# A change to a kernel

A Trainium2 kernel in raw Bass. Each change is traced through the code before it is run; then its result is given, and at the end why.

## The inputs

From the reference program:

~~~python
D_MODEL = 1024
BATCH = 1
SEQ = 2048
DEPTH = 1
DEC_BATCH = 8
DEC_SEQ = 16
PAST_LEN = 1024
CHUNK = 64
HEAD_DIM = 64
N_HEADS_A = 8
N_HEADS_B = 8
WIDTH_A = N_HEADS_A * HEAD_DIM
WIDTH_B = N_HEADS_B * HEAD_DIM
MIX_WIDTH = WIDTH_A + WIDTH_B
Q_BLOCK = 128
LEFT_CHUNKS = 8
LEFT_REACH = LEFT_CHUNKS * CHUNK
BAND = LEFT_REACH + CHUNK
REL_CLIP = 128
D_FF = -(-(8 * D_MODEL) // (3 * 256)) * 256
D_IN = 3 * WIDTH_A + N_HEADS_A + 3 * WIDTH_B
EPS = 1e-6
SCALE = HEAD_DIM ** -0.5
kernel_name = "hymba_fox_chunkband_stream_encoder"
_drawn_inputs = setup_inputs
def setup_inputs(seed: int = 0) -> dict:
    key = jax.random.key(seed)
    ks = jax.random.split(key, 20)
    nrm = jax.random.normal
    f32 = jnp.float32
    b_len = min(LEFT_REACH, PAST_LEN)
    gain = lambda k, n: 1.0 + 0.05 * nrm(k, (DEPTH, n), f32)
    return {
        "x_prompt": nrm(ks[0], (BATCH, SEQ, D_MODEL), f32),
        "x_sample": nrm(ks[1], (DEC_BATCH, DEC_SEQ, D_MODEL), f32),
        "cache_a_k": nrm(ks[2], (DEPTH, DEC_BATCH, PAST_LEN, N_HEADS_A, HEAD_DIM), f32),
        "cache_a_v": nrm(ks[3], (DEPTH, DEC_BATCH, PAST_LEN, N_HEADS_A, HEAD_DIM), f32),
        "cache_a_logf": jax.nn.log_sigmoid(4.0 + nrm(ks[4], (DEPTH, DEC_BATCH, PAST_LEN, N_HEADS_A), f32)),
        "cache_b_k": nrm(ks[5], (DEPTH, DEC_BATCH, b_len, N_HEADS_B, HEAD_DIM), f32),
        "cache_b_v": nrm(ks[6], (DEPTH, DEC_BATCH, b_len, N_HEADS_B, HEAD_DIM), f32),
        "norm_mix_pre": gain(ks[7], D_MODEL),
        "w_in": nrm(ks[8], (DEPTH, D_MODEL, D_IN), f32) * D_MODEL ** -0.5,
        "b_forget": 4.0 + 0.5 * nrm(ks[9], (DEPTH, N_HEADS_A), f32),
        "rel_bias": 0.1 * nrm(ks[10], (DEPTH, N_HEADS_B, 2 * REL_CLIP + 1), f32),
        "gain_out_a": gain(ks[11], WIDTH_A),
        "gain_out_b": gain(ks[12], WIDTH_B),
        "w_out": nrm(ks[13], (DEPTH, MIX_WIDTH, D_MODEL), f32) * MIX_WIDTH ** -0.5,
        "norm_mix_post": gain(ks[14], D_MODEL),
        "norm_ffn_pre": gain(ks[15], D_MODEL),
        "w_gate": nrm(ks[16], (DEPTH, D_MODEL, D_FF), f32) * D_MODEL ** -0.5,
        "w_up": nrm(ks[17], (DEPTH, D_MODEL, D_FF), f32) * D_MODEL ** -0.5,
        "w_down": nrm(ks[18], (DEPTH, D_FF, D_MODEL), f32) * D_FF ** -0.5,
        "norm_ffn_post": gain(ks[19], D_MODEL),
    }
def setup_inputs(seed=0):
    import zlib
    import numpy as np
    out = dict(_drawn_inputs(seed))
    spreads = {}
    factors = {}
    for name, (base, spread) in spreads.items():
        noise = np.random.default_rng([zlib.crc32(name.encode()), seed]).standard_normal(out[name].shape)
        drawn = base * np.exp(spread * noise) if base else spread * noise
        out[name] = __import__('jax').numpy.asarray(drawn.astype(out[name].dtype))
    for name, factor in factors.items():
        out[name] = (out[name] * factor).astype(out[name].dtype)
    return out
~~~

## The kernel

This version passes the check below. Parts that the changes do not touch are left out, as marked.

~~~python
import concourse.bass as bass
from concourse import mybir
from contextlib import ExitStack
F32 = mybir.dt.float32
F32R = mybir.dt.float32r
ALU = mybir.AluOpType
ACT = mybir.ActivationFunctionType
AX = mybir.AxisListType
ds = bass.ds
P = 128
D = 1024
KD = D // P
SEQ = 2048
NB, NQ = 8, 16
# ... lines 15 to 20 left out
NJ = FF // P
# ... lines 22 to 28 left out
class Mem:
    def __init__(self, nc, ctx, tag, keep):
        self.nc, self.ctx, self.tag, self.keep, self.sems = nc, ctx, tag, keep, []
    def sb(self, name, shape, dt=F32):
        return self.ctx.enter_context(self.nc.sbuf_tensor(f"{self.tag}_{name}", shape, dt))
    def ps(self, name, shape):
        return self.ctx.enter_context(self.nc.psum_tensor(f"{self.tag}_{name}", shape, F32))
    def sem(self, name):
        s = self.keep.enter_context(self.nc.semaphore(f"{self.tag}_{name}"))
        self.sems.append(s)
        return s
# ... lines 40 to 48 left out
def norm_inputs(nc, t, xhi, xlo, keep):
    with ExitStack() as ctx:
# ... lines 51 to 60 left out
        s_x = [m.sem(f"s_x{u}") for u in range(2)]
        s_gain, s_ones, s_sq, s_acc, s_tot, s_var, s_std, s_rstd, s_xn, s_hi, s_lo = (
            m.sem(n) for n in ("gain", "ones", "sq", "acc", "tot", "var", "std", "rstd", "xn", "hi", "lo"))
        with nc.Block() as block:
            @block.sync
            def _(sp):
                sp.dma_start(gain[:], t["g_pre"]).then_inc(s_gain, 16)
                for b, (t0, w) in enumerate(TBLK):
                    if b >= 2:
                        sp.wait_ge(s_lo, b - 1)
                    sp.dma_start(x[b % 2][:, :, :w], t["xT"][:, :, t0:t0 + w]).then_inc(s_x[b % 2], 16)
                sp.wait_ge(s_lo, len(TBLK))
            @block.scalar
            def _(act):
                for b, (t0, w) in enumerate(TBLK):
# ... lines 76 to 83 left out
                    for k in range(KD):
                        act.wait_ge(s_xn, b * KD + k + 1)
                        last = nc.scalar.activation(xhi[:, k, t0:t0 + w], x[b % 2][:, k, :w], ACT.Copy)
                        last.then_inc(s_hi, 1)
            @block.gpsimd
            def _(pool):
                for b, (t0, w) in enumerate(TBLK):
                    for k in range(KD):
# ... lines 92 to 97 left out
                        else:
                            pool.wait_ge(s_acc, n)
                            nc.gpsimd.tensor_tensor(acc[:, :w], acc[:, :w], sq[n % 2][:, :w], ALU.add).then_inc(s_acc, 1)
# ... lines 101 to 109 left out
            def _(dve):
                nc.vector.memset(ones[:], 1.0).then_inc(s_ones, 1)
                dve.wait_ge(s_gain, 16)
                for b, (t0, w) in enumerate(TBLK):
                    dve.wait_ge(s_tot, b + 1)
                    nc.vector.tensor_scalar(var[:, :w], tot[:, :w], 1.0 / D, EPS, ALU.mult, ALU.add).then_inc(s_var, 1)
                    dve.wait_ge(s_std, b + 1)
                    nc.vector.reciprocal(rstd[:, :w], var[:, :w]).then_inc(s_rstd, 1)
# ... lines 118 to 121 left out
                    for k in range(KD):
                        dve.wait_ge(s_hi, b * KD + k + 1)
                        last = nc.vector.tensor_tensor(xlo[:, k, t0:t0 + w], x[b % 2][:, k, :w], f32(xhi[:, k, t0:t0 + w]),
                                                       ALU.subtract)
                    last.then_inc(s_lo, 1)
# ... lines 127 to 130 left out
def after(eng, sem, value):
    if not isinstance(value, int) or value > 0:
        eng.wait_ge(sem, value)
# ... lines 134 to 139 left out
def project_in(nc, t, xhi, xlo, keep):
# ... lines 141 to 143 left out
    with ExitStack() as ctx:
# ... lines 145 to 154 left out
        pv = [m.ps(f"pv{u}", [P, 512]) for u in range(2)]
        s_raw = [m.sem(f"raw{u}") for u in range(2)]
        s_zs = [m.sem(f"z_stored{u}") for u in range(NBK)]
        s_vs = [m.sem(f"v_stored{u}") for u in range(2)]
        s_wf, s_hi, s_lo, s_z, s_ze, s_v, s_ve = (m.sem(n) for n in ("wf", "hi", "lo", "z", "ze", "v", "ve"))
# ... lines 160 to 164 left out
        with nc.Block() as block:
            @block.sync
            def _(sp):
                sp.dma_start(wf[:], t["w_f"]).then_inc(s_wf, 16)
                for s in range(NS):
                    if s >= 2:
                        sp.wait_ge(s_lo, s - 1 + 1)
                    sp.dma_start(raw[s % 2][:], t["w_slab"][s]).then_inc(s_raw[s % 2], 16)
            @block.gpsimd
            def _(pool):
                pool.wait_ge(s_wf, 16)
                nc.gpsimd.tensor_copy(wfh[:], wf[:]).then_inc(s_hi, 1)
                for s in range(NS):
# ... lines 178 to 180 left out
                    nc.gpsimd.tensor_copy(hi[s % 2][:], raw[s % 2][:]).then_inc(s_hi, 1)
            @block.vector
            def _(dve):
                dve.wait_ge(s_hi, 1)
                nc.vector.tensor_tensor(wfl[:], wf[:], f32(wfh[:]), ALU.subtract).then_inc(s_lo, 1)
                for s in range(NS):
                    dve.wait_ge(s_hi, s + 2)
                    if s >= 2:
                        slab_done(dve, s - 2)
                    nc.vector.tensor_tensor(lo[s % 2][:], raw[s % 2][:], f32(hi[s % 2][:]), ALU.subtract).then_inc(s_lo, 1)
            @block.tensor
            def _(pe):
                def z_pair(i):
                    for u in range(2):
                        pe.wait_ge(s_lo, 2 * i + u + 2)
# ... lines 196 to 202 left out
                def v_slab(s, u):
                    pe.wait_ge(s_lo, s + NZ + 2)
                    for c in range(NT):
                        n = s * NT + c
                        after(pe, s_ve, n - 1)
                        three(nc, pv[n % 2][:, :CW], KD,
# ... lines 209 to 213 left out
                pe.wait_ge(s_lo, 1)
# ... lines 215 to 220 left out
            def _(act):
# ... lines 222 to 232 left out
                for s in range(NV):
                    for c in range(NT):
# ... lines 235 to 237 left out
                        nc.scalar.activation(vo[n % 2][:], pv[n % 2][:, :CW], ACT.Copy).then_inc(s_ve, 1)
# ... lines 239 to 250 left out
def forget(nc, t, keep, neg_c):
    L = PAST_A + NQ
    with ExitStack() as ctx:
# ... lines 254 to 264 left out
        s_in, s_sm, s_lf, s_out, s_st = (m.sem(n) for n in ("in", "sm", "lf", "out", "st"))
        s_act = m.sem("act")
        with nc.Block() as block:
# ... lines 268 to 283 left out
            def _(act):
                act.wait_ge(s_st, 2)
                nc.scalar.activation(e[:], e[:], ACT.Exp).then_inc(s_act, 1)
# ... lines 287 to 289 left out
            def _(dve):
# ... lines 291 to 296 left out
                step(nc.vector.tensor_scalar(z[:], z[:], bf[:, 0:1], None, ALU.add))
                step(nc.vector.scalar_tensor_tensor(e[:], z[:], -1.0, z[:], ALU.mult, ALU.min))
                dve.wait_ge(s_act, 1)
                step(nc.vector.tensor_scalar(w[:], e[:], 1.0, None, ALU.add))
                step(nc.vector.tensor_scalar(d[:], w[:], -1.0, -1.0, ALU.add, ALU.mult))
                step(nc.vector.tensor_tensor(d[:], d[:], e[:], ALU.add))
                dve.wait_ge(s_act, 2)
                step(nc.vector.reciprocal(w[:], w[:]))
                step(nc.vector.tensor_tensor(d[:], d[:], w[:], ALU.mult))
                step(nc.vector.tensor_tensor(lf[:], lf[:], d[:], ALU.add))
                step(nc.vector.tensor_scalar(z[:], z[:], 0.0, None, ALU.min))
                step(nc.vector.tensor_tensor(lf[:], z[:], lf[:], ALU.subtract))
                step(nc.vector.tensor_tensor_scan(cp[:], lf[:, 0:SEQ], lf[:, 0:SEQ], 0.0, ALU.add, ALU.bypass))
                step(nc.vector.tensor_scalar(ncp[:], cp[:], -1.0, None, ALU.mult))
                dve.wait_ge(s_sm, 16 * NB)
                step(nc.vector.tensor_tensor_scan(css[:], cs[:], cs[:], 0.0, ALU.add, ALU.bypass))
                step(nc.vector.tensor_scalar(css[:], css[:], -1.0, None, ALU.mult))
def band_tables(nc, t, keep, brel):
    EXT = 3 * P
    with ExitStack() as ctx:
        m = Mem(nc, ctx, "tab", keep)
        rb = m.sb("rb", [H, 2 * CLIP + 1])
        ext = m.sb("ext", [H, EXT])
        far = m.sb("far", [P, H])
        s_in, s_ext, s_sk, s_far, s_near, s_wide, s_cut = (m.sem(n) for n in (
            "rel_in", "extended", "skewed", "far_in", "near_in", "far_spread", "cut"))
        with nc.Block() as block:
            @block.sync
            def _(sp):
                sp.dma_start(rb[:], t["rel_bias"]).then_inc(s_in, 16)
                rbd = t["rel_bias"]
                sp.dma_start(far[:], bass.AP(rbd.tensor, rbd.offset + 2 * CLIP, [[0, P], [2 * CLIP + 1, H]]),
                             allow_slow_non_contiguous=True).then_inc(s_far, 16)
                sp.wait_ge(s_ext, 2)
                for p in range(0, P, 16):
                    sp.dma_start(t["skew"][:, p:p + 16, :], ext[:, None, :].to_broadcast([H, 16, EXT])).then_inc(s_sk, 16)
                sp.wait_ge(s_sk, 16 * (P // 16))
                sk = t["skew"]
                for h in range(H):
                    walk = bass.AP(sk.tensor, sk.offset + h * P * EXT + P - 1, [[EXT - 1, P], [1, 2 * P]])
                    sp.dma_start(brel[:, h, 3 * P:5 * P], walk).then_inc(s_near, 16)
                sp.wait_ge(s_near, 16 * H)
            @block.vector
            def _(dve):
                dve.wait_ge(s_in, 16)
                nc.vector.tensor_copy(ext[:, 0:P - 1], rb[:, 2 * CLIP:].to_broadcast([H, P - 1])).then_inc(s_ext, 1)
                nc.vector.tensor_copy(ext[:, P - 1:], rb[:][:, ::-1]).then_inc(s_ext, 1)
                dve.wait_ge(s_far, 16)
                nc.vector.tensor_copy(brel[:, :, 0:3 * P], far[:, :, None].to_broadcast([P, H, 3 * P])).then_inc(s_wide, 1)
            @block.gpsimd
            def _(pool):
                pool.wait_ge(s_wide, 1)
                pool.wait_ge(s_near, 16 * H)
                nc.gpsimd.memset(brel[64:128, :, 0:64], NEG).then_inc(s_cut, 1)
                pool.wait_ge(s_cut, 1)
                nc.gpsimd.memset(brel[0:64, :, 4 * P + 64:5 * P], NEG).then_inc(s_cut, 1)
QB = SEQ // P
NPAIR = 2 * H // 2
NJOB = NPAIR * QB
def job_tiles(n):
    p, i = divmod(n, QB)
    first = max(0, i - 4) if p >= NPAIR // 2 else 0
    return list(range(first, i + 1))
def job_groups(n):
    tiles = job_tiles(n)
    k = -(-len(tiles) // 4)
    cut = [len(tiles) * g // k for g in range(k + 1)]
    return [tiles[cut[g]:cut[g + 1]] for g in range(k)]
def counted(sizes):
    out = [0]
    for s in sizes:
        out.append(out[-1] + s)
    return out
def attend_order():
    out = []
    for n in range(-2, NJOB):
        scored = [("score", n + 2, g) for g in range(len(job_groups(n + 2)))] if n + 2 < NJOB else []
        turned = [("turn", n, g) for g in range(len(job_groups(n)))] if n >= 0 else []
        parts = max(len(turned), 1)
        done = 0
        for x in range(parts):
            upto = -(-len(scored) * (x + 1) // parts)
            out += turned[x:x + 1]
            out += scored[done:upto]
            done = upto
    return out
# ... lines 383 to 389 stand in the diff
        return (G // 2 + 1) if dve else 2 * (G + 1) - (G // 2 + 1)
    with ExitStack() as ctx:
        m = Mem(nc, ctx, "att", keep)
        raw = [m.sb(f"raw{u}", [P, 512]) for u in range(NRAW)]
        kh = [m.sb(f"kh{u}", [P, SEQ], F32R) for u in range(2)]
        kl = [m.sb(f"kl{u}", [P, SEQ], F32R) for u in range(2)]
        qh = [m.sb(f"qh{u}", [P, SEQ], F32R) for u in range(2)]
        ql = [m.sb(f"ql{u}", [P, SEQ], F32R) for u in range(2)]
        vv = [m.sb(f"vv{u}", [P, QB, P]) for u in range(2)]
        bb = [m.sb(f"bb{u}", [P, 2, SEQ]) for u in range(2)]
# ... lines 400 to 406 stand in the diff
        eye = m.sb("eye", [P, P])
        ones = m.sb("ones", [P, 2, P])
        negs = m.sb("negs", [P, 2, P])
        below = m.sb("below", [P, 2, P], F32R)
        above = m.sb("above", [P, 2, P], F32R)
        S = [[m.ps(f"s{e}{u}", [P, 512]) for u in range(2)] for e in range(2)]
        pt = [m.ps(f"pt{u}", [P, 512]) for u in range(2)]
        po = [m.ps(f"po{u}", [P, 512]) for u in range(2)]
        s_raw = [m.sem(f"raw{u}") for u in range(NRAW)]
# ... lines 416 to 424 stand in the diff
            return (0, 128 * p) if fox(p) else (2 * GW, 128 * (p - NPAIR // 2))
        def splits_at(n):
            p, i = divmod(n, QB)
            return [8 * (p + 1) + i - 4] if p + 1 < NPAIR and 4 <= i < 12 else []
        def last_of(n, g):
            return g == len(job_groups(n)) - 1
        with nc.Block() as block:
            @block.sync
            def _(sp):
                def load_raw(x):
                    p, c = divmod(x, 8)
                    base, off = rows(p)
                    r0 = base + off + (GW if c < 4 else 0)
                    if x >= NRAW:
                        sp.wait_ge(s_lo, x - NRAW + 1)
                    sp.dma_start(raw[x % NRAW][:], t["zT"][r0:r0 + P, (c % 4) * 512:(c % 4 + 1) * 512]).then_inc(s_raw[x % NRAW], 16)
                def load_v(p):
                    u = p % 2
                    if p >= 2:
                        sp.wait_ge(s_pv, A0[QB * (p - 1)])
                    sp.dma_start(vv[u][:], t["v"][0:SEQ, p * P:(p + 1) * P].rearrange("(a p) c -> p a c", p=P)).then_inc(s_v[u], 16)
                def load_bias(p):
                    u = p % 2
                    if p >= 2:
                        sp.wait_ge(s_bi, 2 * A0[QB * (p - 1)])
                    for e in range(2):
                        sp.dma_start(bb[u][:, e, :], neg_c[2 * p + e:2 * p + e + 1, :].to_broadcast([P, SEQ])).then_inc(s_b[u], 16)
                def store(n):
                    p, i = divmod(n, QB)
                    sp.wait_ge(s_ev, n + 1)
                    sp.dma_start(mix_rows(t)[i * P:(i + 1) * P, p * P:(p + 1) * P], os_[n % NOS][:]).then_inc(s_os[n % NOS], 16)
                for x in range(NRAW):
                    load_raw(x)
                load_bias(0)
                load_v(0)
                for x in range(NRAW, 8):
                    load_raw(x)
                for n in range(NJOB):
                    p, i = divmod(n, QB)
                    if p + 1 < NPAIR:
                        if i < 8:
                            load_raw(8 * (p + 1) + i)
                        if i == 2:
                            load_v(p + 1)
                        if i == 3 and fox(p + 1):
                            load_bias(p + 1)
                    if n >= 1:
                        store(n - 1)
                store(NJOB - 1)
                for u in range(NOS):
                    sp.wait_ge(s_os[u], 16 * (NJOB // NOS))
            @block.gpsimd
            def _(pool):
                nc.gpsimd.memset(eye[:], 0.0).then_inc(s_pool, 1)
                pool.wait_ge(s_pool, 1)
                nc.gpsimd.memset(ones[:], 1.0).then_inc(s_pool, 1)
                pool.wait_ge(s_pool, 2)
                nc.gpsimd.memset(negs[:], NEG).then_inc(s_pool, 1)
                pool.wait_ge(s_pool, 3)
                nc.gpsimd.affine_select(out=eye[:], in_=eye[:], compare_op=ALU.not_equal, fill=1.0, base=0,
                                        pattern=[[-1, P]], channel_multiplier=1).then_inc(s_pool, 1)
                for e in range(2):
                    r = slice(64 * e, 64 * e + 64)
                    pool.wait_ge(s_pool, 4 + 2 * e)
                    nc.gpsimd.affine_select(out=ones[r], in_=ones[r], compare_op=ALU.is_ge, fill=0.0, base=0,
                                            pattern=[[64, 2], [-1, P]], channel_multiplier=1).then_inc(s_pool, 1)
                    pool.wait_ge(s_pool, 5 + 2 * e)
                    nc.gpsimd.affine_select(out=negs[r], in_=negs[r], compare_op=ALU.is_ge, fill=0.0, base=-1,
                                            pattern=[[-64, 2], [1, P]], channel_multiplier=-1).then_inc(s_pool, 1)
            @block.tensor
            def _(pe):
                def score(n, g):
                    p, i = divmod(n, QB)
                    u = p % 2
                    k = A0[n] + g
                    tiles = job_groups(n)[g]
                    w = len(tiles) * P
                    c0 = tiles[0] * P
                    q = slice(i * P, (i + 1) * P)
                    diag = fox(p) and tiles[-1] == i
                    if i == 0:
                        pe.wait_ge(s_lo, 8 * (p + 1))
                    if k >= 2:
                        pe.wait_ge(s_bi, 2 * (k - 1))
                    for x, (a, b) in enumerate(((qh, kh), (qh, kl), (ql, kh))):
                        for e in range(2):
                            r = slice(64 * e, 64 * e + 64)
                            last = nc.tensor.matmul(S[e][k % 2][:, :w], a[u][r, q], b[u][r, c0:c0 + w], start=(x == 0),
                                                    stop=(x == 2 and not diag), skip_group_check=True)
                    if diag:
                        for x in range(2):
                            for e in range(2):
                                r = slice(64 * e, 64 * e + 64)
                                last = nc.tensor.matmul(S[e][k % 2][:, w - P:w], below[r, x, :], above[r, x, :], start=False,
                                                        stop=(x == 1), skip_group_check=True)
                    last.then_inc(s_sc, 1)
                def copied(G):
                    pe.wait_ge(s_ca, copies(G, False))
                    pe.wait_ge(s_cd, copies(G, True))
                def turn(n, g):
                    G = A0[n] + g
                    tiles = job_groups(n)[g]
                    t0 = job_tiles(n)[0]
# ... lines 528 to 535 stand in the diff
                                r = slice(64 * x, 64 * x + 64)
                                to = (4 * e + j) * 64
                                last = nc.tensor.transpose(pt[x][:, to:to + 64], sx[n % NSX][r, e, c:c + P], eye[r, r])
                    last.then_inc(s_tr, 1)
                def values(n, g):
                    p = n // QB
                    u = p % 2
                    G = A0[n] + g
                    copied(G)
                    if g == 0:
                        if n % QB == 0:
                            pe.wait_ge(s_v[u], 16 * (p // 2 + 1))
                        if n >= 2:
                            pe.wait_ge(s_ev, n - 1)
                    groups = job_groups(n)
                    for j, kt in enumerate(groups[g]):
                        for e in range(2):
                            r = slice(64 * e, 64 * e + 64)
                            last = nc.tensor.matmul(po[n % 2][r, 0:P], vv[u][:, kt, r], pts[G % NPT][:, e, j, :],
                                                    start=(g == 0 and j == 0),
                                                    stop=(g == len(groups) - 1 and j == len(groups[g]) - 1), skip_group_check=True)
                    last.then_inc(s_pv, 1)
                def turn_out(n):
                    pe.wait_ge(s_ot, n + 1)
                    for x in range(2):
                        r = slice(64 * x, 64 * x + 64)
                        last = nc.tensor.matmul(po[n % 2][r, P:2 * P], ot[n % 2][:, r], eye[:], start=True, stop=True,
                                                skip_group_check=True)
                    last.then_inc(s_to, 1)
                pe.wait_ge(s_cst, 1)
                held, ended = [], []
                for what, n, g in ORDER:
                    if what == "score":
                        score(n, g)
                    else:
                        if (A0[n] + g) % 2 == 0:
                            for x in ended:
                                turn_out(x)
                            ended = []
                            for x in held[:-1]:
                                values(*x)
                                if last_of(*x):
                                    ended.append(x[0])
                            held = held[-1:]
                        turn(n, g)
                        held.append((n, g))
                for x in ended:
                    turn_out(x)
                ended = []
                for x in held:
                    values(*x)
                    if last_of(*x):
                        ended.append(x[0])
                for x in ended:
                    turn_out(x)
            @block.scalar
            def _(act):
                def split_high(x):
                    p, c = divmod(x, 8)
                    u = p % 2
                    cs = slice((c % 4) * 512, (c % 4 + 1) * 512)
                    act.wait_ge(s_raw[x % NRAW], 16 * (x // NRAW + 1))
                    if p >= 2:
                        act.wait_ge(s_sc, A0[QB * (p - 1)])
                    if c < 4:
# ... lines 601 to 613 stand in the diff
                        return
                    k = len(job_groups(n)[g])
                    act.wait_ge(s_tr, G + 1)
                    if G >= NPT:
                        act.wait_ge(s_pv, G - NPT + 1)
                    nc.scalar.activation(pts[G % NPT][:, :, 0:k, 64 * x:64 * x + 64],
                                         pt[x][:].rearrange("p (e j q) -> p e j q", e=2, q=64)[:, :, 0:k, :], ACT.Copy).then_inc(s_ca, 1)
# ... lines 621 to 636 stand in the diff
            @block.vector
            def _(dve):
                def split_low(x):
                    p, c = divmod(x, 8)
                    u = p % 2
                    cs = slice((c % 4) * 512, (c % 4 + 1) * 512)
                    dve.wait_ge(s_hi, x + 1)
                    if c < 4:
                        nc.vector.tensor_tensor(kl[u][:, cs], raw[x % NRAW][:], f32(kh[u][:, cs]), ALU.subtract).then_inc(s_lo, 1)
                    else:
                        nc.vector.scalar_tensor_tensor(ql[u][:, cs], raw[x % NRAW][:], SCALE, f32(qh[u][:, cs]), ALU.mult,
                                                       ALU.subtract).then_inc(s_lo, 1)
                def biased(n, g):
                    p, i = divmod(n, QB)
                    u = p % 2
                    k = A0[n] + g
                    tiles = job_groups(n)[g]
                    t0 = job_tiles(n)[0]
                    w = len(tiles) * P
                    c = (tiles[0] - t0) * P
                    dve.wait_ge(s_sc, k + 1)
                    if g == 0:
                        if i == 0 and fox(p):
                            dve.wait_ge(s_b[u], 32 * (p // 2 + 1))
                        if n >= NSX:
                            dve.wait_ge(s_tr, A0[n - NSX + 1])
                    for e in range(2):
                        if fox(p):
                            bias = bb[u][:, e, tiles[0] * P:tiles[0] * P + w]
                        else:
                            b0 = (tiles[0] - i + 4) * P
                            bias = brel[:, 2 * (p - NPAIR // 2) + e, b0:b0 + w]
                        low = nm[n % NSX][:, e:e + 1]
                        if g > 0:
                            dve.wait_ge(s_bi, 2 * (k - 1) + e + 1)
                        nc.vector.tensor_tensor_reduce(sx[n % NSX][:, e, c:c + w], S[e][k % 2][:, :w], bias, -1.0,
                                                       3.0e38 if g == 0 else low, ALU.add, ALU.min, low).then_inc(s_bi, 1)
                def copy(n, g):
                    G = A0[n] + g
                    if not by_dve(G, 1):
                        return
                    k = len(job_groups(n)[g])
                    dve.wait_ge(s_tr, G + 1)
                    if G >= NPT:
                        dve.wait_ge(s_pv, G - NPT + 1)
                    nc.vector.tensor_copy(pts[G % NPT][:, :, 0:k, 64:128],
                                          pt[1][:].rearrange("p (e j q) -> p e j q", e=2, q=64)[:, :, 0:k, :]).then_inc(s_cd, 1)
                def outward(n):
                    dve.wait_ge(s_pv, A0[n + 1])
                    if n >= 2:
# ... lines 687 to 693 stand in the diff
                        dve.wait_ge(s_os[n % NOS], 16 * (n // NOS))
                    nc.vector.tensor_tensor(os_[n % NOS][:].rearrange("p (e c) -> p e c", e=2),
                                            po[n % 2][:, P:2 * P].rearrange("p (e c) -> p e c", e=2),
                                            rc[n % 2][:, :, None].to_broadcast([P, 2, HD]), ALU.mult).then_inc(s_ev, 1)
                dve.wait_ge(s_pool, 8)
                nc.vector.tensor_copy(below[:], ones[:])
                nc.vector.tensor_copy(above[:], negs[:])
                nc.vector.drain().then_inc(s_cst, 1)
                for x in range(8):
                    split_low(x)
                held, ended = [], []
                for what, n, g in ORDER:
                    if what == "score":
                        biased(n, g)
                    else:
                        if (A0[n] + g) % 2 == 0:
                            for x in ended:
                                evict(x)
                                for y in splits_at(x):
                                    split_low(y)
                            ended = []
                            for x in held[:-1]:
                                if last_of(*x):
                                    outward(x[0])
                                    ended.append(x[0])
                            held = held[-1:]
                        copy(n, g)
                        held.append((n, g))
                for x in ended:
                    evict(x)
                ended = []
                for x in held:
                    if last_of(*x):
                        outward(x[0])
                        ended.append(x[0])
                for x in ended:
                    evict(x)
def attend_streams(nc, t, keep):
    NKA, NKB = PAST_A // P, PAST_B // P
    CH = GW // P
    NST = 2 * NB
    NKV, NBT, NEW = 4, 3, NKA
    EXT = PAST_B + 2 * NQ
    LMAX = PAST_A + NQ
    def band_of(n):
        return n // NB
    def nk(n):
        return NKB if band_of(n) else NKA
    def pieces(n):
        L = nk(n) * P
        return [(i, c, 512) for i, c in enumerate(range(0, L, 512))] + [(2, L, NQ)]
    def halves(n):
        return 1 if band_of(n) else 2
    P0 = counted(len(pieces(n)) for n in range(NST))
    with ExitStack() as ctx:
        m = Mem(nc, ctx, "str", keep)
        kr = [m.sb(f"kr{u}", [P, CH, PAST_A]) for u in range(NKV)]
        vr = [m.sb(f"vr{u}", [P, NKA + 1, GW]) for u in range(NKV)]
        bt = [m.sb(f"bt{u}", [P, LMAX]) for u in range(NBT)]
        qr = m.sb("qr", [P, 2, CH, P])
        kn = m.sb("kn", [P, 2, CH, P])
        qb = m.sb("qb", [P, 2, CH, NB, 2 * NQ])
        x = [m.sb(f"x{u}", [P, LMAX]) for u in range(2)]
        nm = [m.sb(f"nm{u}", [P, 1]) for u in range(2)]
        sums = [m.sb(f"sums{u}", [P, 1]) for u in range(2)]
        inv = [m.sb(f"inv{u}", [P, 1]) for u in range(2)]
        pts = [m.sb(f"pts{u}", [P, NKA + 1, P]) for u in range(2)]
        om = [m.sb(f"om{u}", [P, P]) for u in range(2)]
        own = m.sb("own", [P, GW])
        mine = m.sb("mine", [P, P])
        fold = m.sb("fold", [P, NQ])
        fc = m.sb("fc", [P, CH, 2 * NQ])
        seen = m.sb("seen", [P, NQ])
        late = m.sb("late", [P, NQ])
        eye = m.sb("eye", [P, P])
        mo = [m.sb(f"mo{v}", [P, NB, P]) for v in range(2)]
        rb = m.sb("rb", [H, 2 * CLIP + 1])
        ext = m.sb("ext", [H, EXT])
        ps = m.ps("ps", [P, 3, 512])
        pt = m.ps("pt", [P, 3, 512])
        po = m.ps("po", [P, 512])
        pm = m.ps("pm", [P, 512])
        l_k = [m.sem(f"keys{u}") for u in range(NKV)]
        l_v = [m.sem(f"values{u}") for u in range(NKV)]
        l_b = [m.sem(f"bias{u}") for u in range(NBT)]
        (s_q, s_rb, s_ext, s_sk, s_c, s_dc, s_pad, s_near, s_qb, s_s, s_late, s_x, s_e, s_t, s_ca, s_cd, s_o, s_iv, s_om, s_f, s_mo,
         s_st) = (m.sem(n) for n in (
             "q", "rb", "ext", "skewed", "consts", "consts2", "padded", "near", "block_q", "scores", "late", "biased", "exp", "turned",
             "copied_act", "copied_dve", "pv", "inverse", "masked", "folded", "out", "stored"))
        m.clear_sems()
        with nc.Block() as block:
# ... lines 785 to 834 left out
            def _(pool):
# ... lines 836 to 854 left out
                for n in range(NB):
                    pool.wait_ge(l_b[n % NBT], 16 * (n // NBT + 1))
                    nc.gpsimd.tensor_tensor(bt[n % NBT][:, PAST_A:], bt[n % NBT][:, PAST_A:], late[:], ALU.add).then_inc(s_late, 1)
            @block.tensor
            def _(pe):
                def scores(n):
# ... lines 861 to 867 left out
                    for i, c0, w in pieces(n):
# ... lines 869 to 873 left out
                def turn(n):
                    pe.wait_ge(s_e, n + 1)
                    if n >= 1:
                        pe.wait_ge(s_ca, n)
                        pe.wait_ge(s_cd, sum(halves(y) for y in range(n)))
# ... lines 879 to 882 left out
                def values(n):
                    u = n % NKV
                    pe.wait_ge(s_ca, n + 1)
                    pe.wait_ge(s_cd, sum(halves(y) for y in range(n + 1)))
# ... lines 887 to 889 left out
                    tiles = list(range(nk(n))) + [NEW]
                    for a in tiles:
# ... lines 892 to 915 left out
            def _(act):
                def exps(n):
                    act.wait_ge(s_x, P0[n + 1])
                    if n >= 2:
                        act.wait_ge(s_iv, n - 1)
                    w = nk(n) * P + NQ
                    nc.scalar.activation(x[n % 2][:, :w], x[n % 2][:, :w], ACT.Exp, bias=nm[n % 2][:], scale=-1.0,
                                         accum_out=sums[n % 2][:]).then_inc(s_e, 1)
                def copy(n):
# ... lines 925 to 927 left out
                    nc.scalar.activation(pts[n % 2][:, 0:4, :].rearrange("p a t -> p (a t)"), pt[:, 0, :], ACT.Copy).then_inc(s_ca, 1)
                act.wait_ge(s_pad, 1)
                exps(0)
                for n in range(NST):
                    if n + 1 < NST:
                        exps(n + 1)
                    copy(n)
            @block.vector
            def _(dve):
# ... lines 937 to 956 left out
                nc.vector.tensor_tensor_scan(seen[:], fold[:], fold[:], 0.0, ALU.add, ALU.bypass)
# ... lines 958 to 960 left out
                nc.vector.tensor_tensor(mv, ov[:, 0], ov[:, 1], ALU.add)
# ... lines 962 to 966 left out
                nc.vector.tensor_tensor(mv, mv, ov[:, 2], ALU.add)
                dve.drain()
                nc.vector.tensor_tensor(mv, mv, ov[:, 3], ALU.add)
                dve.drain().then_inc(s_dc, 1)
                def biased(n):
                    dve.wait_ge(s_s, n + 1)
                    if band_of(n) == 0:
                        dve.wait_ge(s_late, n + 1)
                        bias = bt[n % NBT]
                    else:
                        dve.wait_ge(s_near, 16 * H)
                        bias = bt[NB % NBT]
                    if n >= 2:
                        dve.wait_ge(s_t, n - 1)
                    for j, (i, c0, w) in enumerate(pieces(n)):
                        if j > 0:
                            dve.wait_ge(s_x, P0[n] + j)
                        nc.vector.tensor_tensor_reduce(x[n % 2][:, c0:c0 + w], ps[:, i, :w], bias[:, c0:c0 + w], -1.0,
                                                       3.0e38 if j == 0 else nm[n % 2][:], ALU.add, ALU.min, nm[n % 2][:]).then_inc(s_x, 1)
                def copy(n):
# ... lines 987 to 989 left out
                    if band_of(n) == 0:
                        nc.vector.tensor_copy(pts[n % 2][:, 4:8, :].rearrange("p a t -> p (a t)"), pt[:, 1, :]).then_inc(s_cd, 1)
                    nc.vector.tensor_copy(pts[n % 2][0:NQ, NEW, :], pt[0:NQ, 2, 0:P]).then_inc(s_cd, 1)
                def masked(n):
                    dve.wait_ge(s_e, n + 1)
                    nc.vector.reciprocal(inv[n % 2][:], sums[n % 2][:]).then_inc(s_iv, 1)
# ... lines 996 to 1013 left out
def mix_out(nc, t, keep):
    HALF = 512
    with ExitStack() as ctx:
# ... lines 1017 to 1043 left out
        py = [m.ps(f"py{u}", [P, D]) for u in range(2)]
        ph = m.ps("ph", [P, D])
        l_w = [m.sem(f"w{u}") for u in range(2)]
        l_o = [m.sem(f"o{u}") for u in range(3)]
        l_x = [m.sem(f"x{u}") for u in range(3)]
        st1 = [m.sem(f"x1_stored{u}") for u in range(3)]
        sth = [m.sem(f"h_stored{u}") for u in range(2)]
        (s_g, s_wg, s_wh, s_wl, s_c, s_sq, s_var, s_r, s_on, s_to, s_oh, s_ol, s_y, s_s1, s_v1, s_r1, s_y1, s_x1,
         s_s2, s_v2, s_r2, s_h, s_th, s_ht) = (m.sem(n) for n in (
             "gains", "w_gained", "w_high", "w_low", "consts", "squares", "var", "rms", "normed", "o_turned", "high", "low",
# ... lines 1054 to 1057 left out
        with nc.Block() as block:
            @block.sync
            def _(sp):
# ... lines 1061 to 1063 left out
                def load(x):
                    if x >= 3:
                        sp.wait_ge(s_to, x - 2)
# ... lines 1067 to 1089 left out
            def _(act):
                def squares(x):
# ... lines 1092 to 1094 left out
                    for g in range(2):
                        gs = slice(g * GW, (g + 1) * GW)
                        nc.scalar.activation(j0[x % 2][:, gs], o[x % 3][:, gs], ACT.Square, accum_out=ss[x % 2][:, g:g + 1]).then_inc(s_sq, 1)
                def high(x):
                    act.wait_ge(s_to, x + 1)
# ... lines 1100 to 1102 left out
                def first_sum(x):
# ... lines 1104 to 1106 left out
                    nc.scalar.activation(j1[x % 2][:], py[x % 2][:], ACT.Square, accum_out=s1[x % 2][:]).then_inc(s_s1, 1)
                def second_sum(x):
# ... lines 1109 to 1111 left out
                    nc.scalar.activation(j2[x % 2][:], x1[x % 3][:], ACT.Square, accum_out=s2[x % 2][:]).then_inc(s_s2, 1)
                def hidden(x):
# ... lines 1114 to 1116 left out
                    nc.scalar.activation(h[x % 2][:], x1[x % 3][:], ACT.Copy, scale=r2[x % 2][:, 0:1]).then_inc(s_h, 1)
                squares(0)
                act.wait_ge(s_g, 48)
                for k in range(KD):
                    act.wait_ge(l_w[k % 2], 16 * (k // 2 + 1))
                    nc.scalar.activation(wr[k % 2][:], wr[k % 2][:], ACT.Copy, scale=g_mix[:, k:k + 1]).then_inc(s_wg, 1)
# ... lines 1123 to 1166 left out
            def _(pe):
                def turn_o(x):
# ... lines 1169 to 1173 left out
                    last.then_inc(s_to, 1)
# ... lines 1175 to 1203 left out
            def _(dve):
                def variance(x):
                    dve.wait_ge(s_sq, 2 * x + 2)
                    nc.vector.tensor_scalar(ss[x % 2][:], ss[x % 2][:], 1.0 / GW, EPS, ALU.mult, ALU.add).then_inc(s_var, 1)
# ... lines 1208 to 1225 left out
                def resid(x):
                    dve.wait_ge(s_s1, x + 1)
                    nc.vector.tensor_scalar(s1[x % 2][:], s1[x % 2][:], 1.0 / D, EPS, ALU.mult, ALU.add).then_inc(s_v1, 1)
                def resid_add(x):
# ... lines 1230 to 1238 left out
                    nc.vector.tensor_tensor(x1[x % 3][:], y[:], xr[x % 3][:], ALU.add).then_inc(s_x1, 1)
                def second(x):
                    dve.wait_ge(s_s2, x + 1)
                    nc.vector.tensor_scalar(s2[x % 2][:], s2[x % 2][:], 1.0 / D, EPS, ALU.mult, ALU.add).then_inc(s_v2, 1)
# ... lines 1243 to 1266 left out
def feed_forward(nc, t, keep):
    NBL = (NT + 2) // 3
    TM = 3 * P
    assert NJ % 2 == 0 and NT % 3 == 2
    with ExitStack() as ctx:
# ... lines 1272 to 1295 left out
        py = m.ps("py", [P, 3, D])
        lw = [m.sem(f"wg{u}") for u in range(2)]
        ld = [m.sem(f"wd{u}") for u in range(2)]
        (s_g, s_pw, s_h, s_x1, s_gh, s_gl, s_dh, s_dl, s_hh, s_hl, s_pg, s_pu, s_sg, s_a, s_ah, s_al, s_dn, s_ye, s_yv, s_ss,
         s_vv, s_rr, s_y1, s_y2, s_st) = (m.sem(n) for n in (
# ... lines 1301 to 1321 left out
        with nc.Block() as block:
# ... lines 1323 to 1386 left out
            def _(act):
# ... lines 1388 to 1404 left out
                def step(b, nt, j, u):
                    n = b * NJ + j
                    more = not (isinstance(j, int) and j + 1 == NJ and isinstance(b, int) and b == NBL - 1)
                    if more:
# ... lines 1409 to 1412 left out
                    if more:
# ... lines 1414 to 1424 left out
                def sums(b):
# ... lines 1426 to 1429 left out
                    for q in range(tiles_of(b)):
                        nc.scalar.activation(junk[:], ys[:, q, :], ACT.Square, accum_out=ss[:, q:q + 1]).then_inc(s_ss, 1)
# ... lines 1432 to 1435 left out
                walk(act, step, lambda b: sums(b - 1), nothing, lambda b: hidden(b + 1), evict)
                sums(NBL - 1)
            @block.gpsimd
            def _(pool):
                nc.gpsimd.memset(power[:], -0.5).then_inc(s_pw, 1)
                pool.wait_ge(s_pw, 1)
                def last(b, nt):
# ... lines 1443 to 1445 left out
                    for q in range(nt):
                        pool.wait_ge(s_y1, 3 * b + q + 1)
                        nc.gpsimd.tensor_tensor(x1[:, q, :], x1[:, q, :], ys[:, q, :], ALU.add).then_inc(s_y2, 1)
# ... lines 1449 to 1451 left out
            def _(dve):
# ... lines 1453 to 1467 left out
                def step(b, nt, j, u):
                    n = b * NJ + j
                    w = nt * P
                    more = not (isinstance(j, int) and j + 1 == NJ and isinstance(b, int) and b == NBL - 1)
                    if more:
# ... lines 1473 to 1482 left out
                    if more:
# ... lines 1484 to 1492 left out
                def scaled(b):
# ... lines 1494 to 1497 left out
                    nc.vector.tensor_scalar(vv[:, :nt], ss[:, :nt], 1.0 / D, EPS, ALU.mult, ALU.add).then_inc(s_vv, 1)
# ... lines 1499 to 1507 left out
def encoder(nc, t):
    neg_c = nc.dram_tensor("mid_neg_c", (H, SEQ), F32, kind="Internal").ap()
    with ExitStack() as keep:
# ... lines 1511 to 1516 left out
        with ExitStack() as ctx:
            brel = ctx.enter_context(nc.sbuf_tensor("brel", [P, H, 5 * P], F32))
# ... lines 1519 to 1582 left out
~~~

## The check

Each version is built for the chip and then run in the instruction-level simulator with its race detector on. The run must end, and the outputs must be finite and agree with the reference within bounds. A version can fail by a data race, a semaphore race, a deadlock, NaN or inf, wrong values, a read of memory that it has not written, or a refusal by the build. The simulator fills memory that was never written with NaN and refuses most reads of bytes that still belong to an earlier tile.

## Change 1, to the kernel above

~~~diff
--- before.py
+++ after.py
@@ -383,7 +383,7 @@
 def attend_prompt(nc, t, keep, brel, neg_c):
     A0 = counted(len(job_groups(n)) for n in range(NJOB))
     ORDER = attend_order()
-    NPT, NSX, NSM, NOS, NRAW = 3, 3, 6, 4, 4
+    NPT, NSX, NSM, NOS, NRAW = 3, 3, 4, 4, 4
     def by_dve(G, x):
         return x == 1 and G % 2 == 0
     def copies(G, dve):
@@ -400,7 +400,8 @@
         sx = [m.sb(f"sx{u}", [P, 2, SEQ]) for u in range(NSX)]
         pts = [m.sb(f"pts{u}", [P, 2, 4, P]) for u in range(NPT)]
         ot = [m.sb(f"ot{u}", [P, P]) for u in range(2)]
-        sums = [m.sb(f"sums{u}", [P, 2]) for u in range(NSM)]
+        sums = [m.sb(f"sums{u}", [P, 2, 4]) for u in range(NSM)]
+        total = [m.sb(f"total{u}", [P, 2]) for u in range(2)]
         os_ = [m.sb(f"os{u}", [P, P]) for u in range(NOS)]
         nm = [m.sb(f"nm{u}", [P, 2]) for u in range(NSX)]
         rc = [m.sb(f"rc{u}", [P, 2]) for u in range(2)]
@@ -416,9 +417,9 @@
         s_v = [m.sem(f"v{u}") for u in range(2)]
         s_b = [m.sem(f"bias{u}") for u in range(2)]
         s_os = [m.sem(f"o_stored{u}") for u in range(NOS)]
-        (s_pool, s_cst, s_hi, s_lo, s_sc, s_bi, s_ex, s_tr, s_ca, s_cd, s_pv, s_ot, s_to, s_rc, s_ev) = (m.sem(n) for n in (
+        (s_pool, s_cst, s_hi, s_lo, s_sc, s_bi, s_ex, s_tr, s_ca, s_cd, s_pv, s_ot, s_to, s_rc, s_ev, s_tt) = (m.sem(n) for n in (
             "pool_consts", "consts", "split_high", "split_low", "scores", "biased", "exp", "turned", "copied_act",
-            "copied_dve", "pv", "o_out", "o_turned", "recip", "evicted"))
+            "copied_dve", "pv", "o_out", "o_turned", "recip", "evicted", "totals"))
         def fox(p):
             return p < NPAIR // 2
         def rows(p):
@@ -528,8 +529,7 @@
                     if G >= 1:
                         copied(G - 1)
                     for e in range(2):
-                        if g == 0:
-                            pe.wait_ge(s_ex, 2 * n + e + 1)
+                        pe.wait_ge(s_ex, 2 * G + e + 1)
                         for j, kt in enumerate(tiles):
                             c = (kt - t0) * P
                             for x in range(2):
@@ -601,13 +601,22 @@
                         nc.scalar.activation(kh[u][:, cs], raw[x % NRAW][:], ACT.Copy).then_inc(s_hi, 1)
                     else:
                         nc.scalar.activation(qh[u][:, cs], raw[x % NRAW][:], ACT.Copy, scale=SCALE).then_inc(s_hi, 1)
-                def exps(n, e):
+                def exps(n, g, e):
                     act.wait_ge(s_bi, 2 * (A0[n + 1] - 1) + e + 1)
-                    w = len(job_tiles(n)) * P
+                    tiles = job_groups(n)[g]
+                    c = (tiles[0] - job_tiles(n)[0]) * P
+                    w = len(tiles) * P
                     if n >= NSM:
                         act.wait_ge(s_ev, n - NSM + 1)
-                    nc.scalar.activation(sx[n % NSX][:, e, :w], sx[n % NSX][:, e, :w], ACT.Exp, bias=nm[n % NSX][:, e:e + 1],
-                                         scale=-1.0, accum_out=sums[n % NSM][:, e:e + 1]).then_inc(s_ex, 1)
+                    nc.scalar.activation(sx[n % NSX][:, e, c:c + w], sx[n % NSX][:, e, c:c + w], ACT.Exp, bias=nm[n % NSX][:, e:e + 1],
+                                         scale=-1.0, accum_out=sums[n % NSM][:, e, g:g + 1]).then_inc(s_ex, 1)
+                def exps_beside(n, y):
+                    if n + 1 >= NJOB:
+                        return
+                    slots = 2 * len(job_groups(n))
+                    pieces = [(g, e) for g in range(len(job_groups(n + 1))) for e in range(2)]
+                    for g, e in pieces[-(-len(pieces) * y // slots):-(-len(pieces) * (y + 1) // slots)]:
+                        exps(n + 1, g, e)
                 def copy(n, g, x):
                     G = A0[n] + g
                     if by_dve(G, x):
@@ -621,16 +630,13 @@
                 for x in range(8):
                     split_high(x)
                 for e in range(2):
-                    exps(0, e)
+                    exps(0, 0, e)
                 for what, n, g in ORDER:
                     if what == "turn":
-                        more = n + 1 < NJOB
                         copy(n, g, 0)
-                        if more and g == 0:
-                            exps(n + 1, 0)
+                        exps_beside(n, 2 * g)
                         copy(n, g, 1)
-                        if more and g == (0 if last_of(n, 0) else 1):
-                            exps(n + 1, 1)
+                        exps_beside(n, 2 * g + 1)
                         if last_of(n, g):
                             for x in splits_at(n):
                                 split_high(x)
@@ -687,7 +693,10 @@
                         dve.wait_ge(s_to, n - 1)
                     nc.vector.tensor_copy(ot[n % 2][:], po[n % 2][:, 0:P]).then_inc(s_ot, 1)
                 def evict(n):
-                    nc.vector.reciprocal(rc[n % 2][:], sums[n % NSM][:]).then_inc(s_rc, 1)
+                    k = len(job_groups(n))
+                    nc.vector.tensor_reduce(total[n % 2][:], sums[n % NSM][:, :, 0:k], AX.X, ALU.add).then_inc(s_tt, 1)
+                    dve.wait_ge(s_tt, n + 1)
+                    nc.vector.reciprocal(rc[n % 2][:], total[n % 2][:]).then_inc(s_rc, 1)
                     dve.wait_ge(s_rc, n + 1)
                     dve.wait_ge(s_to, n + 1)
                     if n >= NOS:
~~~

### Trace

1. The hunks, in order.
 - `NPT, NSX, NSM, NOS, NRAW = 3, 3, 4, 4, 4`: NSM goes from 6 to 4, so there are four `sums` slots.
 - `sums` becomes `[P, 2, 4]` per slot; `total`, two `[P, 2]` buffers, is new.
 - Semaphore `s_tt` is added.
 - PE `turn`: the wait moves from once per job, `2 * n + e + 1`, to once per group, `2 * G + e + 1`.
 - ACT `exps` takes a group and works on columns `c:c + w`; `exps_beside` spreads the pieces of job n+1 over the turns of job n.
 - The ACT main loop calls `exps(0, 0, e)` and `exps_beside`.
 - DVE `evict` reduces `sums` into `total`, waits on `s_tt`, and takes the reciprocal of `total`.

2. Space. `sums` was 6 x 8 = 48 bytes per partition and is now 4 x 32 = 128; `total` adds 16. The growth is under 100 bytes before padding, so no sum is needed.

3. Does the `s_ex` count agree between ACT and PE? ACT issues pieces in the order (g0,e0), (g0,e1), (g1,e0), and so on, one increment each. Piece (n,g,e) is therefore number 2*(A0[n]+g)+e+1, which is exactly `2 * G + e + 1`. Job 0 has one tile and one group, so `exps(0, 0, e)` gives 1 and 2, and turn G=0 waits for 1 and 2. The counts agree.

4. Does `exps_beside` issue every piece once? Job 3 (1 group) to job 4 (2 groups): slots 2, pieces 4, slices [0:2], [2:4]. Job 15 (4 groups) to job 16 (1 group): slots 8, pieces 2. The bounds are ceil(2y/8) = 0,1,1,1,1,2,2,2,2, so piece 0 goes at y=0 and piece 1 at y=4. The last bound always equals the number of pieces, so nothing is lost or doubled.

5. Is the exponent's bias final when a piece starts? `act.wait_ge(s_bi, 2 * (A0[n + 1] - 1) + e + 1)` still waits for the last group of that job and e, so `nm` holds the full minimum. Each piece writes its own `sums[..., e, g]`, and at most 16 tiles give 4 groups, so the index fits.

6. `evict`: `tensor_reduce` reads `sums[:, :, 0:k]`, [P,2,k], along X into [P,2], all in SBUF on VectorE, which is legal. The k columns read are the ones written. The reciprocal waits `s_tt >= n + 1`. The wait matters, since the Trainium skill's Vector engine page says program order alone does not make a same-engine read-after-write safe. The read of `sums` follows the exponents through `outward`'s wait on `s_pv`, whose matmuls depend on the turns, which waited on `s_ex`. `total[n % 2]` is overwritten two evicts later, after the wait on the intervening job's `s_rc`, so DVE's earlier reader is past.

7. Reuse of a `sums` slot: `if n >= NSM: act.wait_ge(s_ev, n - NSM + 1)`. For job m this now needs evict(m-4); before, it was evict(m-6). Question: can evict(m-4) always happen before ACT needs it? ACT issues exps(m) during the turns of job m-1.

8. Where DVE issues evict. On even G it evicts `ended`, then calls `outward` on `held[:-1]`. Traced: G=0 holds [0]; G=1 gives [0,1]; G=2 processes 0 and keeps [1]; G=4 processes 1,2 and keeps [3]. So even G processes G-3 and G-2, and the evict comes at the next even G. A job with last group L is evicted at L+4 when L is even and L+5 when L is odd.

9. First trips. Jobs 0 to 3 own groups 0,1,2,3; job 4 owns 4,5. exps(4), beside turn 3, needs evict(0), issued at G=4. DVE before G=4 needs copy of G=2 and the biases up to score job 5, which PE issues after turn 3. Turn 3 needs exps(3), which has no `s_ev` wait. No block here. exps(5), beside turn 4 (G=4,5), needs evict(1), L=1, issued at G=6. Before it DVE handles scores of job 6, placed within job 4's turns, and PE's turns of job 4 need exps(4), not exps(5). It proceeds.

10. Pair boundary. A fox pair has 4*1+4*2+4*3+4*4 = 40 groups, so A0[16]=40 and job 15 owns 36 to 39, L=39, odd. Jobs 16,17,18,19 are i=0..3 with one group each: 40,41,42,43. Job 20 owns 44,45. At G=40 `held` is [37,38,39]; 37 and 38 are processed and 39 kept. At G=42 `held` is [39,40,41]: `outward(15)` and `outward(16)` run, `ended` = [15,16]. Evict(15) is issued only at G=44.

11. ACT at turn 18 (G=42): after copy(18,0,0), `exps_beside(18, 0)` calls exps(19,0,0), which waits `s_ev >= 19 - 4 + 1 = 16`, that is evict(15). Evict(14), L=35, was issued at G=40, so `s_ev` stands at 15.

12. What DVE must do before G=44. `attend_order` puts turn 18, score 20, turn 19, both scores of 21, then turn 20 (G=44). DVE must therefore complete `biased(21, 0)`, which waits `s_sc >= k + 1`. PE issues score(21,0) after turn(19,0) in the same ORDER. Turn(19,0), G=43, waits `s_ex >= 2 * 43 + 1 = 87`, the increment of exps(19,0,0).

13. The ring closes: exps(19,0,0) on ACT waits evict(15); evict(15) on DVE is behind biased(21,0); that waits score(21,0) on PE; that is behind turn(19,0), which waits exps(19,0,0). Could another path raise `s_ev`? Only `evict` increments it, once per job, and each queue issues its waits in order. With NSM=6 the same point waited `s_ev >= 14`, already reached at G=40.

14. Are earlier jobs safe? exps(18), beside turn 17, needs evict(14), issued at G=40, ahead of turn 16. exps(17) needs evict(13), earlier still. Job 19 is the first stop, independent of timing.

15. Weighing. Counts, slices, operand forms and the new reduction hold. The shortened `sums` ring meets the delayed evict at the second pair and stops ACT, DVE and PE together on every schedule. No race or wrong value was found ahead of it. The forecast is a hang.

Verdict before the run: it deadlocks (chance of passing: 3 in 100).

### Result

The version deadlocked.

~~~text
DeadlockException: Deadlock detected!
simulate(): machine quiescent with 42 timeline(s) still parked — deadlock:
  core 0 I-14573: parked on SemWait { wait: SyncWait { sync_type: semaphore, id: 168, ant_name: Some("att_evicted"), wait_mode: sem_ge_imm, wait_value: Some(16), wait_reg: None }, receive_overhead_ns: 8 }
  core 0 I-17582: parked on SemWait { wait: SyncWait { sync_type: semaphore, id: 158, ant_name: Some("att_scores"), wait_mode: sem_ge_imm, wait_value: Some(47), wait_reg: None }, receive_overhead_ns: 11 }
  core 0 I-20182: parked on SemWait { wait: SyncWait { sync_type: semaphore, id: 96, ant_name: Some("barrier_Pool_Activation_PE_DVE_SP_gather"), wait_mode: sem_ge_imm, wait_value: Some(4), wait_reg: None }, receive_overhead_ns: 8 }
  core 0 I-4478: parked on SemWait { wait: SyncWait { sync_type: semaphore, id: 168, ant_name: Some("att_evicted"), wait_mode: sem_ge_imm, wait_value: Some(16), wait_reg: None }, receive_overhead_ns: 0 }
  core 0 I-6406: parked on SemWait { wait: SyncWait { sync_type: semaphore, id: 160, ant_name: Some("att_exp"), wait_mode: sem_ge_imm, wait_value: Some(87), wait_reg: None }, receive_overhead_ns: 29 }
[cut]
~~~

## Trying a fix

Steps 11 to 13 found this ring. ACT's `att_evicted` wait for 16 is `exps(19, 0, 0)`, PE's `att_exp` wait for 87 is turn G=43, and DVE's `att_scores` wait for 47 is `biased(21, 0)`. NSM=4 closed it; a fifth `sums` slot lowers the first wait to 15.

~~~diff
--- before.py
+++ after.py
@@ -384,5 +384,5 @@
     A0 = counted(len(job_groups(n)) for n in range(NJOB))
     ORDER = attend_order()
-    NPT, NSX, NSM, NOS, NRAW = 3, 3, 4, 4, 4
+    NPT, NSX, NSM, NOS, NRAW = 3, 3, 5, 4, 4
     def by_dve(G, x):
         return x == 1 and G % 2 == 0
~~~

With five slots, `exps(19)` needs evict(14), issued at G=40. `exps(20)` needs evict(15) at G=44; PE reaches `turn_out(15)` there after turn G=43 and the scores of job 21, none of which needs `exps(20)`. Later pair starts repeat this pattern. The extra slot costs 32 bytes per partition. The printed tensors come to about 207.5 KiB of roughly 208, so space is the main risk, with any hidden race behind the hang next. Chance of passing: 86 in 100.

The patched version was refused by the build.

~~~text
AssertionError: ran out of SBUF while allocating tensor att_above (dt.float32r[128, 2, 128]); need 1024B, have 992B (base=228352, top=229344)
  line 1579, in kernel: encoder(nc, t)
  line 1529, in encoder: attend_prompt(nc, t, keep, brel, neg_c)
  line 412, in attend_prompt: above = m.sb("above", [P, 2, P], F32R)
  line 33, in sb: return self.ctx.enter_context(self.nc.sbuf_tensor(f"{self.tag}_{name}", shape, dt))
~~~

### A second try, on top of the first

The first try's cause stands untested, but its patch fell short on space, so the build refused before any run. `att_above` needs 1024 bytes per partition and 992 are left, a gap of 32. The version before built and ran with four `sums` slots, so the fifth slot, 2 * 4 * 4 = 32 bytes, is the gap; that version had filled SBUF to the last 32-byte unit. The change also added two `total` buffers of 2 * 4 = 8 bytes each, and the gap fits each taking a whole unit, likely by padding. A repair that keeps five slots must free 32 bytes. One `total` tensor `[P, 2, 2]`, 16 bytes, indexed by `n % 2`, holds both values in one unit. No slot of another ring is given up, and the waits stay as they are.

~~~diff
--- before.py
+++ after.py
@@ -402,5 +402,5 @@
         ot = [m.sb(f"ot{u}", [P, P]) for u in range(2)]
         sums = [m.sb(f"sums{u}", [P, 2, 4]) for u in range(NSM)]
-        total = [m.sb(f"total{u}", [P, 2]) for u in range(2)]
+        total = m.sb("total", [P, 2, 2])
         os_ = [m.sb(f"os{u}", [P, P]) for u in range(NOS)]
         nm = [m.sb(f"nm{u}", [P, 2]) for u in range(NSX)]
@@ -695,7 +695,7 @@
                 def evict(n):
                     k = len(job_groups(n))
-                    nc.vector.tensor_reduce(total[n % 2][:], sums[n % NSM][:, :, 0:k], AX.X, ALU.add).then_inc(s_tt, 1)
+                    nc.vector.tensor_reduce(total[:, n % 2, :], sums[n % NSM][:, :, 0:k], AX.X, ALU.add).then_inc(s_tt, 1)
                     dve.wait_ge(s_tt, n + 1)
-                    nc.vector.reciprocal(rc[n % 2][:], total[n % 2][:]).then_inc(s_rc, 1)
+                    nc.vector.reciprocal(rc[n % 2][:], total[:, n % 2, :]).then_inc(s_rc, 1)
                     dve.wait_ge(s_rc, n + 1)
                     dve.wait_ge(s_to, n + 1)
~~~

The merge should return 32 bytes, so `above` gets exactly its 1024; no printed SBUF allocation of `attend_prompt` follows it. Both halves of `total` are touched only by DVE, at disjoint columns, with the `s_tt` and `s_rc` waits between uses. With five slots `exps(19)` waits for 15, reached at G=40, so the ring stays open. What remains is the exact fit, and a race or a later block that the hang may have hidden. Chance of passing: 88 in 100.

The patched version passed the check.

The run confirms that five `sums` slots open the ring and that one `total` tensor makes them fit; it was not run on a chip. It cures the fault. Given up: one slot against the original six, and separate `total` buffers. Two parked waits name 16, where the first try ties one to ACT; the other is likely `store(15)`. The fit also bears out the padding: 32 bytes were missing, and joining two buffers of 8 bytes into one of 16, which leaves the data the same size, freed enough. The size of the unit is inferred from these numbers. No second place needs mending.

## Why change 1 failed

The deciding rule comes from the code: each queue meets its waits in order, so a slot's waiter must not hold up work that stands before the freeing instruction on the freeing engine's queue. A chip would hang too (not run). Six slots protected these lines, because every eviction that they asked for was issued before the turn beside which ACT asked.

The build's rule for space is separate: all SBUF tensors open together must fit in each partition, padding included. The changed version had no spare unit, so one more slot had to be paid for.

The trace in hindsight. Steps 10 to 13 decided it, and the run's waits confirm the ring; A0[21] = 46, a value the trace left unstated, gives the DVE wait. Recounted: jobs 4 to 18 find their evictions in time, so "Job 19 is the first stop" holds. Step 2 counted the growth before padding and skipped the sum; the first try met that limit. The patched version keeps the per-group exponents and the reduction into `total` that steps 3 to 6 cleared, with `total` as one tensor; its pass is consistent with those steps.

To carry over. When a ring of per-job slots is shortened, find at which group the freeing instruction is really issued, also where long jobs give way to one-group jobs, and check that the wait for the slot does not hold up work the freeing engine must finish first.
